# A change to a kernel

A Trainium2 kernel in raw Bass. Each change is traced through the code before it is run; then its result is given, and at the end why.

## The inputs

From the reference program:

~~~python
D_MODEL = 1024
BATCH = 1
SEQ = 512
DEPTH = 1
DEC_BATCH = 8
DEC_SEQ = 8
PAST_LEN = 2048
PAGE_SIZE = 128
A_GROUPS = ((128, 1), (512, 4), (2048, 16))
A_N_GROUPS = 3
A_HEADS = 8
A_HEAD_DIM = 64
A_WIDTH = A_HEADS * A_HEAD_DIM
A_STEPS = 128
A_BLOCK = 128
B_CHUNK = 128
B_GROUPS = 8
B_WIDTH = D_MODEL
B_GROUP_DIM = B_WIDTH // B_GROUPS
MOE_GROUPS = 4
MOE_EXPERTS_PER_GROUP = 4
MOE_EXPERTS = MOE_GROUPS * MOE_EXPERTS_PER_GROUP
MOE_TOP_K = 2
MOE_HIDDEN = 512
EPS = 1e-6
IN_COLS = 3 * A_N_GROUPS * A_WIDTH + 2 * B_WIDTH + 2 * D_MODEL
kernel_name = 'hybrid_dilated_attn_sgu_hmoe_step'
_drawn_inputs = setup_inputs
def setup_inputs(seed: int = 0) -> dict:
    key = jax.random.key(seed)
    ks = iter(jax.random.split(key, 40))
    def nrm(shape, scale):
        return jax.random.normal(next(ks), shape, jnp.float32) * scale
    L, D = DEPTH, D_MODEL
    x_prompt = nrm((BATCH, SEQ, D), 1.0)
    x_sample = nrm((DEC_BATCH, DEC_SEQ, D), 1.0)
    cache_kv_w128 = nrm((L, DEC_BATCH, min(A_GROUPS[0][0], PAST_LEN), 2, A_HEADS, A_HEAD_DIM), 1.0)
    cache_kv_w512 = nrm((L, DEC_BATCH, min(A_GROUPS[1][0], PAST_LEN), 2, A_HEADS, A_HEAD_DIM), 1.0)
    cache_kv_w2048 = nrm((L, DEC_BATCH, min(A_GROUPS[2][0], PAST_LEN), 2, A_HEADS, A_HEAD_DIM), 1.0)
    c_prompt = nrm((BATCH, D), 1.0)
    c_sample = nrm((DEC_BATCH, D), 1.0)
    return {
        'x_prompt': x_prompt,
        'x_sample': x_sample,
        'cache_kv_w128': cache_kv_w128,
        'cache_kv_w512': cache_kv_w512,
        'cache_kv_w2048': cache_kv_w2048,
        'c_prompt': c_prompt,
        'c_sample': c_sample,
        'w_ada': nrm((L, D, 6 * D), 0.5 * D ** -0.5),
        'b_ada': nrm((L, 6 * D), 0.02),
        'norm1_g': 1.0 + nrm((L, D), 0.05),
        'norm2_g': 1.0 + nrm((L, D), 0.05),
        'w_in': nrm((L, D, IN_COLS), D ** -0.5),
        'sgu_ln_g': 1.0 + nrm((L, B_WIDTH), 0.05),
        'sgu_ln_b': nrm((L, B_WIDTH), 0.02),
        'sgu_w': jnp.tril(nrm((L, B_GROUPS, B_CHUNK, B_CHUNK), B_CHUNK ** -0.5)),
        'sgu_b': 1.0 + nrm((L, B_GROUPS, B_CHUNK), 0.1),
        'w_pa': nrm((L, A_WIDTH, D), A_WIDTH ** -0.5),
        'w_pb': nrm((L, B_WIDTH, D), B_WIDTH ** -0.5),
        'w_o': nrm((L, D, D), D ** -0.5),
        'w_route_group': nrm((L, D, MOE_GROUPS), D ** -0.5),
        'b_route_group': nrm((L, MOE_GROUPS), 0.01),
        'w_route_expert': nrm((L, MOE_GROUPS, D, MOE_EXPERTS_PER_GROUP), D ** -0.5),
        'b_route_expert': nrm((L, MOE_GROUPS, MOE_EXPERTS_PER_GROUP), 0.01),
        'w_gate': nrm((L, MOE_EXPERTS, D, MOE_HIDDEN), D ** -0.5),
        'w_up': nrm((L, MOE_EXPERTS, D, MOE_HIDDEN), D ** -0.5),
        'w_down': nrm((L, MOE_EXPERTS, MOE_HIDDEN, D), MOE_HIDDEN ** -0.5),
        'normf_g': 1.0 + nrm((D,), 0.05),
        'w_ada_final': nrm((D, 2 * D), 0.5 * D ** -0.5),
        'b_ada_final': nrm((2 * D,), 0.02),
    }
def setup_inputs(seed=0):
    import zlib
    import numpy as np
    out = dict(_drawn_inputs(seed))
    spreads = {}
    factors = {'cache_kv_w128': 5.943,
     'cache_kv_w512': 2.905,
     'norm2_g': 3.394,
     'sgu_ln_b': 2.753,
     'sgu_b': 4.274,
     'b_route_group': 8.0,
     'b_route_expert': 8.0,
     'cache_kv_w2048': 4.329}
    for name, (base, spread) in spreads.items():
        noise = np.random.default_rng([zlib.crc32(name.encode()), seed]).standard_normal(out[name].shape)
        drawn = base * np.exp(spread * noise) if base else spread * noise
        out[name] = __import__('jax').numpy.asarray(drawn.astype(out[name].dtype))
    for name, factor in factors.items():
        out[name] = (out[name] * factor).astype(out[name].dtype)
    return out
~~~

## The kernel

This version passes the check below. Parts that the changes do not touch are left out, as marked.

~~~python
from contextlib import ExitStack
import numpy as np
import concourse.bass as bass
from concourse import mybir
F32 = mybir.dt.float32
F32R = mybir.dt.float32r
U32 = mybir.dt.uint32
ALU = mybir.AluOpType
ACT = mybir.ActivationFunctionType
AX = mybir.AxisListType
P = 128
D = 1024
KD = D // P
SEQ, NB, NT = 512, 8, 8
NS = NB * NT
TILES = 5
ROWS = [P] * 4 + [NS]
TOK = SEQ + NS
H, DH = 8, 64
AW = H * DH
# ... lines 21 to 23 left out
CH = 512
# ... lines 25 to 29 left out
SLOTS = 4
# ... lines 31 to 44 left out
    at = 0
# ... lines 46 to 115 left out
def copy_keys(tp, KT, kTs, wait_keys_read):
    def copy(eng, unit, b, x):
# ... lines 118 to 128 left out
        if tp.users[u] == "act":
            unit.activation(dst[:, :, 0:STEPS], src, ACT.Copy).then_inc(tp.done(u), 1)
# ... lines 131 to 133 left out
class Ring:
# ... lines 135 to 137 left out
        self.users, self.first = [], {}
    def stage(self, name, uses, user):
        self.first[name] = len(self.users)
        self.users += [user] * uses
    def bank(self, m):
        return self.banks[m % len(self.banks)]
    def wait_empty(self, pe, m):
        if m >= len(self.banks):
            self.wait_emptied(pe, m - len(self.banks))
    def wait_emptied(self, eng, m):
        user = self.users[m]
        eng.wait_ge(self.emptied[user], self.users[:m + 1].count(user))
    def wait_filled(self, eng, m):
        eng.wait_ge(self.filled, m + 1)
    def done(self, m):
        return self.emptied[self.users[m]]
def build(nc, t, out):
    ctx = ExitStack()
    with ctx:
        def sem(name):
            return ctx.enter_context(nc.semaphore(name))
# ... lines 159 to 161 left out
        HT0 = ring_w
        MIX0 = HT0 + 2 * KD * TOK
        WK0 = MIX0 + TILES * D
        KEPT0 = WK0 + WORK
        STAT0 = KEPT0 + 768 * 2 + 1536 + 2304
        base = -(-nc.sbuf_base // 32) * 32
# ... lines 168 to 171 left out
        def c_(name, rows=P):
            a, b = CST[name]
            return cst[0:rows, a:b]
        def shaped(v, shape):
            if len(shape) == 2:
                return v.rearrange("p (a b) -> p a b", a=shape[0])
            if len(shape) == 3:
                return v.rearrange("p (a b c) -> p a b c", a=shape[0], b=shape[1])
            if len(shape) == 4:
                return v.rearrange("p (a b c d) -> p a b c d", a=shape[0], b=shape[1], c=shape[2])
            return v
        def at(start, *shape):
            return shaped(arena[:, start:start + int(np.prod(shape))], shape)
        laid = {}
        def part(start, *shape):
            n = int(np.prod(shape))
            if (start, n) not in laid:
                laid[start, n] = nc.alloc_sbuf_tensor_at(f"part_{start}_{n}", [P, n], F32R, offset=base + 4 * start)
            return shaped(laid[start, n][:, :], shape)
        def parts(start, lo_start, *shape):
            return part(start, *shape), part(lo_start, *shape)
        def slot(n):
            return at((n % SLOTS) * SLOT, SLOT)
        def half_slot(n):
            first = (n % SLOTS) * SLOT
            return at(first, 4, CH), *parts(first + HALF, first, 4, CH)
        hT, hT_lo = parts(HT0, HT0 + KD * TOK, KD, TOK)
        h4_raw = at(HT0, KD, TOK)[:, :, SEQ:TOK]
        h4, h4_lo = parts(KEPT0, KEPT0 + KD * NS, KD, NS)
        mix = at(MIX0, TILES, D)
        qTs = kept[:, 0:768].rearrange("p (g j n) -> p g j n", g=3, j=4)
        kTs = kept[:, 768:1536].rearrange("p (g j n) -> p g j n", g=3, j=4)
# ... lines 204 to 210 stand in the diff
        ob4_raw = at(WK0, KD, TOK)[:, :, SEQ:TOK]
        sguw = at(WK0 + 12288, H, P)
        sguT = at(WK0 + 13312, H, P)
        sguTs = at(WK0 + 14336, H, NS)
        crow = at(MIX0, D)
        modrow = at(MIX0 + 1024, CH)
        modbias = at(MIX0 + 2048, CH)
        junk1 = at(MIX0 + 3072, D)
# ... lines 219 to 221 left out
        qT = at(MIX0 + 7168, 4, SEQ)
        kT = at(MIX0 + 9216, 4, SEQ)
# ... lines 224 to 285 left out
        ahead = [at(WK0 + 12288, 4, CH), at(TAIL0 + 2 * D, 4, CH)]
# ... lines 287 to 296 left out
        ss, rs, lnr = stat[:, 152:157], stat[:, 160:165], stat[:, 168:173]
# ... lines 298 to 302 left out
        const_in, x_in, c_in = sem("const_in"), sem("x_in"), sem("c_in")
        slot_in = [sem(f"slot_in{i}") for i in range(SLOTS)]
        mm_filled, mm_act, mm_dve = sem("mm_filled"), sem("mm_act"), sem("mm_dve")
        tp_filled, tp_act, tp_dve = sem("tp_filled"), sem("tp_act"), sem("tp_dve")
        act_step, dve_step, pool_step = sem("act_step"), sem("dve_step"), sem("pool_step")
        silu_done = sem("silu_done")
        hi_done, lo_done = sem("hi_done"), sem("lo_done")
        turned_hi = sem("turned_hi")
        row_out, mod_in = sem("row_out"), [sem(f"mod_in{n}") for n in range(2)]
        ada_read, ada_out = sem("ada_read"), sem("ada_out")
        samples_read = sem("samples_read")
        rowbias_in = [sem(f"rowbias_in{n}") for n in range(2)]
        q_zero, gain_used = sem("q_zero"), sem("gain_used")
        bias_zero, mix_out, mix_back = sem("bias_zero"), sem("mix_out"), sem("mix_back")
# ... lines 317 to 324 stand in the diff
        vnew_in = [sem(f"vnew_in{i}") for i in range(2)]
        q_spread, kt_read, s_max, s_exp, p_ready = (sem(n) for n in (
            "q_spread", "kt_read", "s_max", "s_exp", "p_ready"))
        def pair(name):
            return [sem(f"{name}{n}") for n in range(2)]
        half_in = [sem(f"half_in{n}") for n in range(MOE_SLOTS)]
        ahead_in = pair("ahead_in")
        idx_in, xg_in, dest_in, y_out = pair("idx_in"), pair("xg_in"), pair("dest_in"), pair("y_out")
        x_filled, x_hi, x_lo, gate_read, gate_filled, sg_done, up_read, up_filled, ac_done = (sem(n) for n in (
            "x_filled", "x_hi", "x_lo", "gate_read", "gate_filled", "sg_done", "up_read", "up_filled", "ac_done"))
        at_filled, at_hi, at_lo, y0_filled, y1_filled, y0_out, y1_out, e_hi, e_lo = (sem(n) for n in (
            "at_filled", "at_hi", "at_lo", "y0_filled", "y1_filled", "y0_out", "y1_out", "e_hi", "e_lo"))
        sq3, var3, sqrt3, y_done, y_final = (sem(n) for n in ("sq3", "var3", "sqrt3", "y_done", "y_final"))
        yg_in = [sem(f"yg_in{i}") for i in range(TILES)]
        x2_done, y_zero, y_zeroed, spread_done, y_gathered, y_gated = (sem(n) for n in (
            "x2_done", "y_zero", "y_zeroed", "spread_done", "y_gathered", "y_gated"))
        pool_turn = sem("pool_turn")
# ... lines 342 to 348 stand in the diff
        lgT_filled, lgT_out, before_done = sem("lgT_filled"), sem("lgT_out"), sem("before_done")
        hot_done, hot_filled, slot_ready = sem("hot_done"), sem("hot_filled"), sem("slot_ready")
        kv_out, abias_in, scored, exped, oin_in, lse_dif, lse_exp, oc_done = (
            sem(n) for n in ("kv_out", "abias_in", "scored", "exped",
                             "oin_in", "lse_dif", "lse_exp", "oc_done"))
# ... lines 354 to 364 stand in the diff
        mm.stage("u", 2 * TILES, "act")
        mm.stage("sgu", 2 * TILES, "dve")
        tp.stage("ob4", 2, "act")
        tp.stage("ob", 2 * (TILES - 1), "dve")
        mm.stage("gb", 2 * TILES, "act")
        mm.stage("pb", 2 * TILES, "dve")
        GT = [(g, i, [i - 1, i] if g == 0 and i else [i]) for g in range(3) for i in range(4)]
        for g in range(3):
            if g == 0:
                mm.stage("q0", TILES, "act")
            mm.stage(f"k{g}", TILES, "dve")
            mm.stage(f"w{g}", TILES, "act")
# ... lines 377 to 422 left out
        w_in, w_ada, w_adaf = t["w_in"][0], t["w_ada"][0], t["w_ada_final"]
        ADA_COLS = 4 * CH
        ada = [(w_ada, t["b_ada"][0], G) for G in range(3)] + [(w_adaf, t["b_ada_final"], 0)]
        QKV = 3 * 3 * AW
        stream, S0 = [], {}
# ... lines 428 to 434 left out
        def put_chunks(name, last, w, js, between=None):
            for j, pair_ in zip(js, last):
                for m, h in zip(pair_, halves(w, j)):
                    put(name, [m], h)
                    split[-1] = True
                    if between is not None:
                        put_ada(between, 1)
# ... lines 442 to 447 left out
        def projected(name, n=1):
            return [(bank_of(name, j, 0), mm.first[name] + TILES * j + TILES - 1) for j in range(n)]
        def tile_by_tile(name):
            last = projected(name, 2)
            return [(last[0][1],) * 2, last[1]]
        def quarters(m):
            return [(mm.bank(m)[64 * q:64 * q + NS, 256 * q:256 * q + 256], slice(256 * q, 256 * q + 256)) for q in range(2)]
        def put_ada(G, count):
            w, _, col = ada[G]
            for _ in range(count):
                k = len(S0.get(f"ada{G}", []))
# ... lines 459 to 465 stand in the diff
        for g in range(3):
            for j, x in enumerate("qkw"):
                put_chunks(f"{x}{g}", projected(f"{x}{g}"), w_in, [3 * j + g], between=g + 1)
            put_ada(g + 1, 2)
        caches = [t[f"cache_kv_w{w}"][0] for w in WINS]
        def keys_of(b, kv, g):
            c = caches[g][b].rearrange("(c r) kv h d -> c r kv (h d)", r=DILS[g])
            return c[:, 0:NC_CLS[g], kv, :]
        def kv_slots(b, kv, last):
            put(f"{'KV'[kv]}{b}", last, [(slice(0, 1), keys_of(b, kv, 0)), (slice(1, 5), keys_of(b, kv, 1))],
                [(slice(0, 8), keys_of(b, kv, 2))])
        for b in range(NB + 1):
# ... lines 478 to 487 left out
        slot_total, totals = [], [0] * SLOTS
# ... lines 489 to 510 left out
        def wait_slot_read(eng, n):
            last = slot_last[n]
            if isinstance(last, tuple):
                eng.wait_ge(ada_read if last[0] == "ada" else tp_filled, last[1] + 1)
            else:
                eng.wait_ge(mm_filled, last + 1)
# ... lines 517 to 523 left out
        def wait_keys_read(eng, n):
            b, x = divmod(n, XT)
            quad = [x < x1_ for _, x1_ in QUADS].index(True)
            if quad == 3:
                eng.wait_ge(mm_filled, mm.first[f"ss{b}"] + 1)
            else:
                eng.wait_ge(kt_read, 3 * b + quad + 1)
        def store_rows(eng, G):
            eng.wait_ge(ada_out, G + 1)
            for j in range(4):
                r, at_ = 4 * (G - 1) + j, 32 * j
                cols = slice((r % 6) * CH, (r % 6 + 1) * CH)
                eng.dma_start(modp[r // 6:r // 6 + 1, cols], row_a[at_:at_ + 1, :]).then_inc(row_out, 16)
                eng.dma_start(mods[r // 6].rearrange("(b t) n -> b t n", t=NT)[:, :, cols],
                              row_a[at_ + 1:at_ + 9, :].unsqueeze(1).to_broadcast([NB, NT, CH])).then_inc(row_out, 16)
        def load_modulation(eng, norm):
            eng.wait_ge(row_out, 32 * (8, 12)[norm])
            for v, which in enumerate((2, 0, 1)):
                cols = slice(v * D, (v + 1) * D)
                eng.dma_start(mod[:, which, 0, :], modp[norm:norm + 1, cols].partition_broadcast(P)).then_inc(mod_in[norm], 16)
# ... lines 544 to 549 stand in the diff
                if split[n]:
                    sp.dma_start(half_slot(n)[0], src).then_inc(slot_in[n % SLOTS], 16)
                else:
                    for part_, a in src if isinstance(src, list) else [(slice(0, src.shape[1]), src)]:
                        dst = slot(n).rearrange("p (k n) -> p k n", n=a.shape[-1])[:, part_, :]
                        sp.dma_start(dst, a).then_inc(slot_in[n % SLOTS], 16)
                for G in range(1, 4):
                    if n == S0[f"ada{G}"][-1] + SLOTS + 1:
                        store_rows(sp, G)
            def load(w, e, at_, h):
                src = w[bass.ds(e, 1)] if at_ < 4 else w[bass.ds(e, 1), :, h * CH:(h + 1) * CH]
                src = src.rearrange("a (k p) n -> p (a k) n", p=P)
                src = src[:, 4 * h:4 * h + 4, :] if at_ < 4 else src
                sp.dma_start(expert_half(at_ + h)[0], src).then_inc(half_in[at_ + h], 16)
            for at_ in range(3):
                last = max(n for n in range(N_SLOTS) if n % SLOTS == at_)
                wait_slot_read(sp, last)
                load(t[("w_gate", "w_up")[at_ // 2]][0], 0, at_ - at_ % 2, at_ % 2)
            sp.wait_ge(mm_filled, mm.first["wo"] + 2 * TILES)
            for h in range(2):
                load(t["w_down"][0], 0, 4, h)
            sp.wait_ge(mm_filled, mm.first["lgT"] + TILES - 1)
            load(t["w_up"][0], 0, 2, 1)
            def next_pair(w, at_, read, n, e):
                for h in range(2):
                    sp.wait_ge(read[h], n)
                    load(w, e, at_, h)
            gate1 = t["w_gate"][0][1].rearrange("(k p) n -> p k n", p=P)
            sp.dma_start(ahead[0], gate1[:, 0:4, :]).then_inc(ahead_in[0], 16)
            sp.wait_ge(h2_out, 16 * TILES)
            sp.dma_start(ahead[1], gate1[:, 4:8, :]).then_inc(ahead_in[1], 16)
            for par in range(2):
                sp.wait_ge(xg_in[par], 16)
# ... lines 583 to 595 left out
            for i in range(TILES):
                sp.wait_ge(y_done, i + 1)
                dst = out["y_prompt"][i * P:(i + 1) * P, :] if i < 4 else out["y_sample"]
                sp.dma_start(dst, x1[0:ROWS[i], i, :]).then_inc(y_final, 16)
            sp.wait_ge(y_final, 16 * TILES)
        @block.gpsimd
        def _(pool):
# ... lines 603 to 611 stand in the diff
                    c0 = col * ADA_COLS + j * CH
                    pool.dma_start(dst[32 * j:32 * j + 9, :], b[c0:c0 + CH].rearrange("(a n) -> a n", a=1
                                                                                     ).partition_broadcast(9)
                                   ).then_inc(signal, 16)
            def row_biases(G):
                if G == 1:
                    pool.memset(rowbias, 0.0).then_inc(rowbias_zero, 1)
                    pool.wait_ge(rowbias_zero, 1)
                if G == 3:
                    pool.wait_ge(ada_out, 2)
                load_biases(rowbias[:, (G - 1) % 2, :], G, rowbias_in[(G - 1) % 2])
            pool.memset(modbias, 0.0).then_inc(bias_zero, 1)
            pool.wait_ge(bias_zero, 1)
            load_biases(modbias, 0, bias_in)
# ... lines 626 to 631 stand in the diff
            pool.dma_start(lnb, t["sgu_ln_b"].partition_broadcast(P)).then_inc(ln_in, 16)
            def add_shift(i, x, shift, scaled, done):
# ... lines 634 to 642 stand in the diff
                pool.dma_start(yd[r * P:(r + 1) * P, :], zeros).then_inc(y_zeroed, 16)
            for i in range(TILES):
                add_shift(i, mix[:, i, :], lnb, vn_scaled, vn_done)
            pool.wait_ge(vn_done, TILES)
            pool.dma_start(out["sgu_v"], mix[0:NS, 4, :]).then_inc(vout, 16)
            for i in range(TILES):
                mm.wait_emptied(pool, bank_of("pb", 1, i))
                pool.dma_start(mixd[i * P:i * P + ROWS[i], :], mix[0:ROWS[i], i, :]).then_inc(mix_out, 16)
            for g in range(3):
                if g == 0:
                    pool.wait_ge(mm_filled, mm.first["pb"] + 10)
                row_biases(g + 1)
                for kind in ((0, 1), (2,), (3,))[g]:
                    if kind < 2:
                        if kind == 0:
                            pool.wait_ge(mm_filled, mm.first["pb"] + 10)
# ... lines 659 to 665 left out
                for part, src in ((0, kn), (1, vn)):
                    for i in range(4):
                        if g == 0 and i < 3:
                            continue
                        rows = kvp if g == 0 else rows_of(kvp, g, i)
                        pool.dma_start(rows[:, part * AW:(part + 1) * AW], src[:, i, :]).then_inc(kv_out, 16)
                pool.dma_start(kvs[:, 0:AW], kn[0:NS, 4, :]).then_inc(kv_out, 16)
                pool.dma_start(kvs[:, AW:2 * AW], vs[0:NS, g, :]).then_inc(kv_out, 16)
                for i in range(4):
                    if g == 2 and i == 3:
                        pool.wait_ge(mm_filled, mm.first["s23"] + 2)
# ... lines 677 to 685 left out
            for b in range(NB):
                if b >= 2:
                    pool.wait_ge(mm_filled, mm.first[f"so{b - 2}"] + 1)
# ... lines 689 to 691 left out
            pool.wait_ge(mm_filled, mm.first[f"ss{NB - 1}"] + 1)
            pool.dma_start(gain, t["norm2_g"].partition_broadcast(P)).then_inc(gain_in, 16)
# ... lines 694 to 699 left out
            pool.dma_start(brt[:, 0:4], t["b_route_group"].partition_broadcast(P)).then_inc(rt_in, 16)
            pool.dma_start(brt[:, 4:20], t["b_route_expert"].rearrange("a g e -> a (g e)").partition_broadcast(P)).then_inc(rt_in, 16)
            pool.wait_ge(row_out, 32 * 8)
            pool.dma_start(shift9[0:1, :], modp[0:1, D:2 * D]).then_inc(shift_in, 16)
            pool.dma_start(shift9[1:9, :], mods[0].rearrange("(b t) n -> b t n", t=NT)[:, 0, D:2 * D]).then_inc(shift_in, 16)
            tp.wait_filled(pool, tp.first[f"ot{NB - 1}"])
            pool.dma_start(mix[:, 0:4, :], mixd[0:SEQ].rearrange("(i p) n -> p i n", p=P)).then_inc(mix_back, 16)
            pool.dma_start(mix[0:NS, 4, :], mixd[SEQ:TOK]).then_inc(mix_back, 16)
            load_modulation(pool, 0)
            mm.wait_emptied(pool, mm.first["pa"] + 9)
            pool.dma_start(x1[:, 0:4, :], t["x_prompt"][0].rearrange("(i p) d -> p i d", p=P)).then_inc(x1_in, 16)
            pool.dma_start(x1[0:NS, 4, :], t["x_sample"].rearrange("b t d -> (b t) d")).then_inc(x1_in, 16)
# ... lines 712 to 715 left out
            pool.dma_start(gain, t["normf_g"].rearrange("(a n) -> a n", a=1).partition_broadcast(P)).then_inc(gain_in, 16)
            pool.wait_ge(h2_out, 16 * TILES)
            for e in range(3):
# ... lines 719 to 721 left out
                pool.indirect_dma_start(xg[:, e % 2, :], None, h2d, bass.IndirectOffsetOnAxis(
                    ap=slot_hot[:, e:e + 1], axis=0), bounds_check=TOK - 1, oob_is_err=False).then_inc(xg_in[e % 2], 16)
# ... lines 724 to 729 left out
            for par in range(2):
                pool.dma_start(yd[2 * TOK + par:2 * TOK + par + 1, :], h2d[par:par + 1, :]).then_inc(y_out[par], 16)
# ... lines 732 to 775 left out
        def _(pe):
            used = [0]
            def slot_wait(n):
                pe.wait_ge(slot_in[n % SLOTS], slot_total[n])
            def transposes(first, u, n, pieces):
                tp.wait_empty(pe, first + u)
                bank = tp.bank(first + u)
                for k, a in enumerate(pieces):
                    ins = nc.tensor.transpose(bank[0:a.shape[-1], k * n:k * n + a.shape[0]], a,
                                              c_("ident", a.shape[0])[:, 0:a.shape[0]])
                ins.then_inc(tp_filled, 1)
# ... lines 787 to 805 left out
            def project(name, lhs, j, g=0, ada_from=None, ahead=(None, None), at_=(1, 1), between=None):
                for half in range(2):
                    tiles = range(4) if paired(name, j) else range(TILES)
                    for i in tiles:
                        if i == at_[half] and ahead[half] is not None:
                            samples_product(*ahead[half], 1 - half)
                        half_product(name, lhs, j, g, half, i)
                        if between is not None:
                            between(half, i)
                    if ada_from is not None:
                        ada_step(g + 1, ada_from + half)
            def samples_product(name, j, lhs, half):
                n = S0[name][2 * j + half]
                slot_wait(n)
                raw, _, _ = half_slot(n)
                m = bank_of(name, j, 4)
                if half == 0:
                    mm.wait_empty(pe, m)
                for k in range(4):
                    for out_, cols in quarters(m):
                        ins = nc.tensor.matmul(out_, lhs[:, 4 * half + k, :], raw[:, k, cols],
                                               start=(half == 0 and k == 0), stop=(half == 1 and k == 3))
                ins.then_inc(samples_read if half == 0 else mm_filled, 1)
            def half_product(name, lhs, j, g, half, i):
# ... lines 830 to 835 left out
                for k in range(4):
                    hi, lo = ((x[:, 4 * half + k, SEQ:TOK] if i == 4 else perm(x[:, 4 * half + k, :], g, i))
                              for x in lhs) if i < 4 or name == "wo" else (h4[:, 4 * half + k, :], h4_lo[:, 4 * half + k, :])
                    three_passes(mm.bank(m)[0:ROWS[i], :], hi, lo, w_hi[:, k, :], w_lo[:, k, :],
                                 half == 0 and k == 0, half == 1 and k == 3)
                if half == 1:
                    tally(mm_filled)
            def turn_and_project(turned, src, name, lhs, ready):
                for i in range(TILES + 1):
                    if i < TILES:
                        ready(i)
# ... lines 847 to 878 stand in the diff
                transposes(tp.first["sgu"], half, P, [sguw[:, 4 * half + k, :] for k in range(4)])
            transposes(tp.first["sgu"], 2, H, [stat[0:H, 384:512]])
            tp.wait_emptied(pe, tp.first["sgu"] + 2)
            m = tp.first["rep"]
            tp.wait_empty(pe, m)
            nc.tensor.matmul(tp.bank(m)[0:NS, 0:NS], c_("rep", NT), sguT[0:NT, :, 0:NT], start=True, stop=True)
            nc.tensor.matmul(tp.bank(m)[0:NS, NS:NS + H], c_("rep", NT), sgubT[0:NT, :],
                             start=True, stop=True).then_inc(tp_filled, 1)
            project("u", H_PARTS, 0, ahead=(("u", 0, h4_raw), ("u", 1, h4_raw)), at_=(1, 2))
            project("u", H_PARTS, 1, ahead=(("u", 1, h4_raw), None))
            tp.wait_emptied(pe, tp.first["rep"])
            for i in range(TILES):
                pe.wait_ge(vn_done, i + 1)
                for half in range(2):
# ... lines 893 to 900 left out
                    ins.then_inc(mm_filled, 1)
# ... lines 902 to 918 left out
            def tile_scores(g, i, keys):
                for kk, kt in enumerate(keys):
                    for par in range(2):
# ... lines 922 to 928 left out
                        ins.then_inc(mm_filled, 1)
            def tile_values(g, i, keys):
# ... lines 931 to 947 left out
                ins.then_inc(mm_filled, 1)
# ... lines 949 to 951 left out
            for g in range(3):
# ... lines 953 to 972 left out
                if g < 2:
                    project(f"q{g + 1}", H_PARTS, 0, g=g + 1, ada_from=0, ahead=ahead_of(f"q{g + 1}", f"k{g + 1}"),
                            at_=(1, 3))
# ... lines 976 to 990 left out
                    nc.tensor.transpose(bank[:, g * P:(g + 1) * P], ssc[:, b % 2, g, 0:P], c_("ident"))
                pe.wait_ge(pn_ready, b + 1)
                nc.tensor.transpose(bank[0:3 * NT, 3 * P:4 * P], pnew, c_("ident")).then_inc(tp_filled, 1)
# ... lines 994 to 1100 left out
            nc.tensor.matmul(tp.bank(u)[:, 0:20], c_("selmod", 9)[:, 0:P], shift_lg9, start=True, stop=True)
            nc.tensor.matmul(tp.bank(u)[0:NS, 20:40], c_("selmod", 9)[:, P:P + NS], shift_lg9, start=True, stop=True
                             ).then_inc(tp_filled, 1)
# ... lines 1104 to 1153 left out
                    nc.tensor.matmul(ada_bank, c_("ident"), x1[:, 0, 0:CH], start=True, stop=True)
# ... lines 1155 to 1158 left out
            nc.tensor.matmul(tp.bank(m)[:, 0:80], c_("before"), mask.rearrange("p i e -> p (i e)"), start=True, stop=False)
# ... lines 1160 to 1176 left out
            ident = c_("ident")
# ... lines 1178 to 1252 left out
        def _(act):
            steps = [0]
            def own(ins):
                steps[0] += 1
                ins.then_inc(act_step, 1)
                act.wait_ge(act_step, steps[0])
# ... lines 1259 to 1263 left out
            def empty(ring, m, dst, n, func, scale=1.0, cols=CH, src=None):
                ring.wait_filled(act, m)
                nc.scalar.activation(dst, ring.bank(m)[0:n, 0:cols] if src is None else src, func,
                                     scale=scale).then_inc(ring.done(m), 1)
            parted = [0]
            def split_to(last):
                for n in range(parted[0], min(last + 1, N_SLOTS)):
                    if split[n]:
                        raw, hi, _ = half_slot(n)
                        act.wait_ge(slot_in[n % SLOTS], slot_total[n])
                        nc.scalar.activation(hi, raw, ACT.Copy).then_inc(hi_done, 1)
                    parted[0] = n + 1
            def turn_hi(first, u, n, dst):
                tp.wait_filled(act, first + u)
                nc.scalar.activation(dst, tp.bank(first + u)[:, 0:4 * n].rearrange("p (k n) -> p k n", k=4),
                                     ACT.Copy).then_inc(turned_hi, 1)
            def turn_in(first, u, n, dst):
                m = first + u
                empty(tp, m, dst, P, ACT.Copy, src=tp.bank(m)[:, 0:4 * n].rearrange("p (k n) -> p k n", k=4))
# ... lines 1283 to 1285 left out
            act.wait_ge(x_in, 32)
            act.wait_ge(stat_set, 1)
            for i in range(TILES):
                n = ROWS[i]
                if i:
                    act.wait_ge(sq_done, i)
                nc.scalar.activation(junk1[0:n, :], x0[0:n, i, :], ACT.Square,
# ... lines 1293 to 1311 stand in the diff
                    if i == 4 and paired(name, j):
                        empty_samples(bank_of(name, j, 4), dst[0:NS, 4, cols], func, scale)
                    else:
                        empty(mm, bank_of(name, j, i), dst[0:n, i, cols], n, func, scale)
            for j in range(2):
                split_to(S0["v"][3] + 2 * j)
                empty_tiles("v", j, mix, ACT.Gelu_apprx_tanh, slice(j * CH, (j + 1) * CH))
# ... lines 1319 to 1341 left out
            def exponentials(g, i, keys):
                nk, job, sc = len(keys), 4 * g + i, scs[i % 2]
                act.wait_ge(scored, job + 1)
                for hp in range(H):
                    ins = nc.scalar.activation(sc[:, hp, 0:nk * P], sc[:, hp, 0:nk * P], ACT.Exp,
                                               bias=oe[:, job % 3, AW + hp:AW + hp + 1],
                                               accum_out=oe[:, job % 3, AW + H + hp:AW + H + hp + 1])
                ins.then_inc(exped, 1)
            def turned(g, i, keys):
# ... lines 1351 to 1382 left out
            for b in range(NB + 2):
# ... lines 1384 to 1386 left out
                if b < NB:
                    for x in range(0, XT, 2):
                        key_copy(act, nc.scalar, b, x)
                    if b == 0:
                        act.wait_ge(lse_dif, 1)
                        nc.scalar.activation(fw, fw, ACT.Exp, scale=-1.0).then_inc(lse_exp, 1)
                if b >= 2:
                    u = tp.first[f"ot{b - 2}"]
                    tp.wait_filled(act, u)
                    nc.scalar.activation(oT[:, :, SEQ + (b - 2) * NT:SEQ + (b - 1) * NT],
                                         tp.bank(u)[:, 0:4 * NT].rearrange("p (j n) -> p j n", j=4),
                                         ACT.Copy).then_inc(tp_act, 1)
                if b < NB:
                    act.wait_ge(s_max, b + 1)
                    for g in range(3):
                        nc.scalar.activation(ssc[:, b % 2, g, :], ssc[:, b % 2, g, :], ACT.Exp,
                                             bias=snm[:, b % 2, g:g + 1],
# ... lines 1404 to 1426 left out
            def turned_z(i, half):
                ks = slice(4 * half, 4 * half + 4)
                turn_in(tp.first["z"], Z_ORDER.index((i, half)), ROWS[i],
                        zT[:, ks, i * P:(i + 1) * P] if i < 4 else zT_s[:, ks, :])
            def root(i):
# ... lines 1432 to 1437 left out
                nc.scalar.activation(rs[0:n, i:i + 1], ssb[0:n, i:i + 1], ACT.Sqrt, scale=1.0 / D,
                                     bias=vara[0:n, i:i + 1]).then_inc(sqrt2, 1)
# ... lines 1440 to 1475 left out
            def result(par, done, after, scale=1.0):
                act.wait_ge(y_out[par], after * 16)
                for c, (filled, out_) in enumerate(((y0_filled, y0_out), (y1_filled, y1_out))):
                    act.wait_ge(filled, done + 1)
                    nc.scalar.activation(yb[:, par, c * CH:(c + 1) * CH], psum[:, 5 + c, :], ACT.Copy,
                                         scale=scale).then_inc(out_, 1)
# ... lines 1482 to 1495 left out
            def ahead_high(h):
                act.wait_ge(ahead_in[h], 16)
                act.wait_ge((gate_read, gate_filled)[h], 1)
                nc.scalar.activation(expert_half(h)[1], ahead[h], ACT.Copy).then_inc(e_hi, 1)
# ... lines 1500 to 1524 left out
            for i in range(TILES):
# ... lines 1526 to 1531 left out
                nc.scalar.activation(rs[0:n, i:i + 1], rs[0:n, i:i + 1], ACT.Sqrt).then_inc(sqrt3, 1)
        @block.vector
        def _(dve):
            steps = [0]
            def own(ins):
                steps[0] += 1
                ins.then_inc(dve_step, 1)
                dve.wait_ge(dve_step, steps[0])
            V = nc.vector
            parted, turned_by_act = [0], [0]
            def split_to(last):
                for n in range(parted[0], min(last + 1, N_SLOTS)):
                    if split[n]:
                        raw, hi, lo = half_slot(n)
                        dve.wait_ge(hi_done, halves_to[n])
                        wait_samples_read(dve, n)
                        V.tensor_tensor(lo, raw, hi, ALU.subtract).then_inc(lo_done, 1)
                    parted[0] = n + 1
            def turn_lo(first, u, n, hi, lo, copies=1):
                turned_by_act[0] += copies
                dve.wait_ge(turned_hi, turned_by_act[0])
                V.tensor_tensor(lo, tp.bank(first + u)[:, 0:4 * n].rearrange("p (k n) -> p k n", k=4), hi,
                                ALU.subtract).then_inc(tp_dve, 1)
            def turn_tile_lo(name, i, hi, lo):
                for half in range(2):
                    ks, cols = slice(4 * half, 4 * half + 4), slice(i * P, i * P + ROWS[i])
                    turn_lo(tp.first[name], 2 * i + half, ROWS[i], hi[:, ks, cols], lo[:, ks, cols])
            V.memset(stat[:, 152:256], 1.0).then_inc(stat_set, 1)
            dve.wait_ge(stat_set, 1)
            own(V.memset(cT, 0.0))
            m = tp.first["c"]
# ... lines 1563 to 1596 stand in the diff
                tp.wait_filled(dve, m)
                V.tensor_tensor(sguT[:, 4 * half:4 * half + 4, :], tp.bank(m)[:, :].rearrange("p (g n) -> p g n", g=4),
                                c_("tril").unsqueeze(1).to_broadcast([P, 4, P]), ALU.mult).then_inc(tp_dve, 1)
            m = tp.first["sgu"] + 2
            tp.wait_filled(dve, m)
            V.tensor_copy(sgubT, tp.bank(m)[:, 0:H]).then_inc(tp_dve, 1)
            for i in (4, 0, 1, 2, 3):
# ... lines 1604 to 1617 left out
            V.tensor_tensor(sguTs[0:NS].rearrange("p g (b t) -> p g b t", b=NB),
                            tp.bank(m)[0:NS, 0:NS].rearrange("p (g t) -> p g t", g=H).unsqueeze(2).to_broadcast([NS, H, NB, NT]),
                            c_("blkt", NS).rearrange("p (b t) -> p b t", b=NB).unsqueeze(1).to_broadcast([NS, H, NB, NT]),
                            ALU.mult).then_inc(tp_dve, 1)
# ... lines 1622 to 1624 left out
            for i in range(TILES):
# ... lines 1626 to 1630 left out
                V.tensor_tensor(v, v, lng[0:n, :], ALU.mult).then_inc(vn_scaled, 1)
            split_to(S0["gb"][1])
            for i in range(TILES):
                n = ROWS[i]
                for half in range(2):
# ... lines 1636 to 1643 left out
                    ins.then_inc(mm_dve, 1)
            split_to(S0["gb"][2])
            dve.wait_ge(y_zeroed, 16 * (2 * TOK // P))
# ... lines 1647 to 1651 left out
            for j in range(2):
                split_to(S0["pb"][1 + 2 * j])
                for i in tile_order("pb", j):
# ... lines 1655 to 1663 left out
                    ins.then_inc(mm_dve, 1)
            def add_bias(g, i, keys):
# ... lines 1666 to 1668 left out
                for kk in range(nk):
                    for par in range(2):
# ... lines 1671 to 1673 left out
                        V.tensor_tensor(sc[:, 4 * par:4 * par + 4, kk * P:(kk + 1) * P],
                                        mm.bank(m)[:, :].rearrange("p (j n) -> p j n", j=4),
                                        abias[:, kind, 4 * par:4 * par + 4, :], ALU.add).then_inc(mm_dve, 1)
# ... lines 1677 to 1864 left out
            own(V.tensor_tensor(fold, c_("ident")[:, 0:20], c_("ident")[:, 32:52], ALU.add))
            own(V.tensor_tensor(fold, fold, c_("ident")[:, 64:84], ALU.add))
            own(V.tensor_tensor(fold, fold, c_("ident")[:, 96:116], ALU.add))
# ... lines 1868 to 2026 left out
                    V.tensor_scalar(spread[:, k, i, :], c_("ident"), w[:, i:i + 1], None, ALU.mult)
# ... lines 2028 to 2084 left out
~~~

## The check

Each version is built for the chip and then run in the instruction-level simulator with its race detector on. The run must end, and the outputs must be finite and agree with the reference within bounds. A version can fail by a data race, a semaphore race, a deadlock, NaN or inf, wrong values, a read of memory that it has not written, or a refusal by the build. The simulator fills memory that was never written with NaN and refuses most reads of bytes that still belong to an earlier tile.

## Change 1, to the kernel above

~~~diff
--- before.py
+++ after.py
@@ -204,7 +204,10 @@
         vs = kept[:, 1536:3072].rearrange("p (g n) -> p g n", g=3)
         oT = kept[:, 3072:5376].rearrange("p (j n) -> p j n", j=4)
         mod = at(WK0, 3, 2, D)
-        gain1 = at(WK0 + 4096, D)
+        gain_rows, gainT = at(WK0 + 4096, P)[0:KD, :], at(WK0 + 4096 + P, KD)
+        modT = at(WK0 + 4096 + P + KD, 2, KD, 9)
+        h_raw = at(HT0 + KD * TOK, KD, TOK)
+        h_part, h_part_lo = ([part(HT0 + (v * KD + k) * TOK, SEQ) for k in range(KD)] for v in range(2))
         lng, lnb = at(WK0 + 5120, D), at(WK0 + 6144, D)
         x0 = at(WK0 + 7168, TILES, D)
         obT, obT_lo = parts(WK0, KEPT0, KD, TOK)
@@ -317,8 +320,10 @@
         bias_in, rowbias_zero = sem("bias_in"), sem("rowbias_zero")
         o_out = [sem(f"o_out{i}") for i in range(3)]
         stat_set = sem("stat_set")
-        gain_in, sq_done, var_done, sqrt_done, hn_done = (sem(n) for n in (
-            "gain_in", "sq_done", "var_done", "sqrt_done", "hn_done"))
+        gain_in, sq_done, var_done, sqrt_done, x_scaled = (sem(n) for n in (
+            "gain_in", "sq_done", "var_done", "sqrt_done", "x_scaled"))
+        h_set, h_hi, h_lo, h4_set, h4_hi, h4_lo_set = (sem(n) for n in (
+            "h_set", "h_hi", "h_lo", "h4_set", "h4_hi", "h4_lo_set"))
         sgu_in, ln_in, lnvar, lnsqrt, vn_done, vout = (sem(n) for n in (
             "sgu_in", "ln_in", "lnvar", "lnsqrt", "vn_done", "vout"))
         sb_in, pn_ready = sem("sb_in"), sem("pn_ready")
@@ -342,7 +347,7 @@
         x1_in, x1_done, h2_done, rt_in, rt_exp_in, rt_exp, mask_done, rows_done, zero_out, tok_out = (
             sem(n) for n in ("x1_in", "x1_done", "h2_done", "rt_in", "rt_exp_in", "rt_exp", "mask_done", "rows_done",
                              "zero_out", "tok_out"))
-        hn_scaled, vn_scaled = sem("hn_scaled"), sem("vn_scaled")
+        vn_scaled = sem("vn_scaled")
         sq2, var2, sqrt2 = sem("sq2"), sem("var2"), sem("sqrt2")
         h2_out, wrt_zero, shift_in = sem("h2_out"), sem("wrt_zero"), sem("shift_in")
         z_done, sqa = pair("z_done"), sem("sqa")
@@ -354,11 +359,9 @@
         mm = Ring([psum[:, b, :] for b in range(5)], mm_filled, mm_act, mm_dve)
         ada_bank = psum[:, 5, :]
         tp = Ring([psum[:, b, :] for b in (6, 7)], tp_filled, tp_act, tp_dve)
-        tp.stage("c", 1, "dve")
-        for s in range(2):
-            mm.stage(f"shift{s}", 2, "act")
-            mm.stage(f"scale{s}", 2, "dve")
-        tp.stage("h", 2 * TILES, "dve")
+        tp.stage("c", 2, "dve")
+        tp.stage("h", 2 * TILES, "act")
+        tp.stage("mod", 1, "dve")
         mm.stage("v", 2 * TILES, "act")
         tp.stage("sgu", 3, "dve")
         tp.stage("rep", 1, "dve")
@@ -459,7 +462,7 @@
                 put(f"ada{G}", [("ada", KD * G + k)],
                     w[k * P:(k + 1) * P, col * ADA_COLS:(col + 1) * ADA_COLS].unsqueeze(1))
         put_ada(0, KD)
-        put_chunks("v", tile_by_tile("v"), w_in, [QKV // CH + 2 + j for j in range(2)])
+        put_chunks("v", projected("v", 2), w_in, [QKV // CH + 2 + j for j in range(2)])
         put_chunks("u", projected("u", 2), w_in, [QKV // CH + j for j in range(2)])
         put_chunks("gb", projected("gb", 2), w_in, [QKV // CH + 6 + j for j in range(2)])
         put_chunks("pb", projected("pb", 2), t["w_pb"][0], range(2))
@@ -544,6 +547,8 @@
                 eng.dma_start(mod[0:NS, which, 1, :], mods[norm, :, cols]).then_inc(mod_in[norm], 16)
         @block.sync
         def _(sp):
+            sp.dma_start(x0[:, 0:4, :], t["x_prompt"][0].rearrange("(i p) d -> p i d", p=P)).then_inc(x_in, 16)
+            sp.dma_start(x0[0:NS, 4, :], t["x_sample"].rearrange("b t d -> (b t) d")).then_inc(x_in, 16)
             for n, src in enumerate(stream):
                 if n >= SLOTS:
                     wait_slot_read(sp, n - SLOTS)
@@ -603,9 +608,7 @@
             pool.dma_start(crow[0:1, :], t["c_prompt"]).then_inc(c_in, 16)
             pool.dma_start(crow[1:1 + NB, :], t["c_sample"]).then_inc(c_in, 16)
             pool.dma_start(cst[:, :], t["consts"]).then_inc(const_in, 16)
-            pool.dma_start(x0[:, 0:4, :], t["x_prompt"][0].rearrange("(i p) d -> p i d", p=P)).then_inc(x_in, 16)
-            pool.dma_start(x0[0:NS, 4, :], t["x_sample"].rearrange("b t d -> (b t) d")).then_inc(x_in, 16)
-            pool.dma_start(gain1, t["norm1_g"].partition_broadcast(P)).then_inc(gain_in, 16)
+            pool.dma_start(gain_rows, t["norm1_g"].rearrange("a (k p) -> (a k) p", p=P)).then_inc(gain_in, 16)
             def load_biases(dst, G, signal):
                 _, b, col = ada[G]
                 for j in range(4):
@@ -626,6 +629,7 @@
             pool.dma_start(slots_d, t["empty_slots"]).then_inc(zero_out, 16)
             pool.dma_start(tok_u.rearrange("p k i a -> p (k i a)"), t["token_places"]).then_inc(zero_out, 16)
             pool.wait_ge(zero_out, 32)
+            pool.wait_ge(slot_in[S0["v"][1] % SLOTS], slot_total[S0["v"][1]])
             pool.dma_start(sguw, t["sgu_w"][0].rearrange("g t s -> t g s")).then_inc(sgu_in, 16)
             pool.dma_start(stat[0:H, 384:512], t["sgu_b"][0]).then_inc(sgu_in, 16)
             pool.dma_start(lng, t["sgu_ln_g"].partition_broadcast(P)).then_inc(ln_in, 16)
@@ -634,9 +638,7 @@
                 n = ROWS[i]
                 pool.wait_ge(scaled, i + 1)
                 nc.gpsimd.tensor_tensor(x[0:n, :], x[0:n, :], shift[0:n, :], ALU.add).then_inc(done, 1)
-            mm.wait_emptied(pool, mm.first["shift1"] + 1)
-            for i in range(TILES):
-                add_shift(i, x0[:, i, :], mod[:, 0, i // 4, :], hn_scaled, hn_done)
+            mm.wait_filled(pool, mm.first["v"])
             nc.gpsimd.memset(zeros, 0.0).then_inc(y_zero, 1)
             pool.wait_ge(y_zero, 1)
             for r in range(2 * TOK // P):
@@ -847,32 +849,40 @@
                         for half in range(2):
                             transposes(tp.first[turned], 2 * i + half, ROWS[i],
                                        [src[0:ROWS[i], i, (4 * half + k) * P:(4 * half + k + 1) * P] for k in range(4)])
-                    if i == TILES and name == "v":
-                        tp.wait_emptied(pe, tp.first[turned] + 2 * TILES - 1)
-                        samples_product("v", 1, h4_raw, 0)
                     if i:
                         for half in range(2):
                             tp.wait_emptied(pe, tp.first[turned] + 2 * (i - 1) + half)
                             half_product(name, lhs, 0, 0, half, i - 1)
-            def spread_rows(rows):
+            def turn_rows(rows):
+                m = tp.first["mod"]
                 pe.wait_ge(ada_out, 1)
-                for s in range(2):
-                    w = (P, NS)[s]
-                    for j in range(4):
-                        m = mm.first[f"shift{s}"] + j
-                        mm.wait_empty(pe, m)
-                        r = slice(32 * j, 32 * j + 9)
-                        nc.tensor.matmul(mm.bank(m)[0:w, :], c_("selmod")[r, s * P:s * P + w], rows[r, :],
-                                         start=True, stop=True).then_inc(mm_filled, 1)
+                tp.wait_empty(pe, m)
+                for q in range(4):
+                    ins = nc.tensor.transpose(tp.bank(m)[:, q * P:(q + 1) * P], rows[:, q * P:(q + 1) * P], c_("ident"))
+                ins.then_inc(tp_filled, 1)
             pe.wait_ge(const_in, 16)
             pe.wait_ge(silu_done, 1)
             transposes(tp.first["c"], 0, 9, [crow[0:9, k * P:(k + 1) * P] for k in range(KD)])
             tp.wait_emptied(pe, tp.first["c"])
+            pe.wait_ge(gain_in, 16)
+            transposes(tp.first["c"], 1, KD, [gain_rows])
             for k in range(KD):
                 ada_step(0, k)
-            spread_rows(modrow)
+                if k >= KD - TILES:
+                    i = k - (KD - TILES)
+                    pe.wait_ge(x_scaled, i + 1)
+                    for half in range(2):
+                        transposes(tp.first["h"], 2 * i + half, ROWS[i],
+                                   [x0[0:ROWS[i], i, (4 * half + q) * P:(4 * half + q + 1) * P] for q in range(4)])
+            turn_rows(modrow)
             H_PARTS = (hT, hT_lo)
-            turn_and_project("h", x0, "v", H_PARTS, lambda i: pe.wait_ge(hn_done, i + 1))
+            def rows_ready(half, i):
+                if half == 0 and i == 3:
+                    pe.wait_ge(h4_lo_set, 1)
+                if half == 0 and i == 4:
+                    pe.wait_ge(h_lo, KD)
+            pe.wait_ge(h_lo, KD // 2)
+            project("v", H_PARTS, 0, ahead=(None, ("v", 1, h4_raw)), at_=(4, 4), between=rows_ready)
             project("v", H_PARTS, 1, ahead=(("v", 1, h4_raw), ("u", 0, h4_raw)))
             pe.wait_ge(sgu_in, 32)
             for half in range(2):
@@ -1293,19 +1303,22 @@
                                      accum_out=ss[0:n, i:i + 1]).then_inc(sq_done, 1)
             act.wait_ge(var_done, 1)
             nc.scalar.activation(rs, rs, ACT.Sqrt).then_inc(sqrt_done, 1)
-            for s in range(2):
-                w = (P, NS)[s]
-                for j in range(2):
-                    m = mm.first[f"shift{s}"] + j
-                    empty(mm, m, mod[0:w, 0, s, j * CH:(j + 1) * CH], w, ACT.Copy)
-            split_to(S0["v"][3])
             for i in range(TILES):
                 for half in range(2):
-                    if i < 4:
-                        turn_hi(tp.first["h"], 2 * i + half, P, hT[:, 4 * half:4 * half + 4, i * P:(i + 1) * P])
-                    else:
-                        turn_hi(tp.first["h"], 2 * i + half, NS, h4_raw[:, 4 * half:4 * half + 4, :])
-                        turn_hi(tp.first["h"], 2 * i + half, NS, h4[:, 4 * half:4 * half + 4, :])
+                    ks = slice(4 * half, 4 * half + 4)
+                    turn_in(tp.first["h"], 2 * i + half, ROWS[i],
+                            h_raw[:, ks, i * P:(i + 1) * P] if i < 4 else h4_raw[:, ks, :])
+            split_to(S0["v"][0])
+            tp.wait_emptied(act, tp.first["mod"])
+            for k in range(KD):
+                x = h_raw[:, k, 0:SEQ]
+                own(nc.scalar.activation(x, x, ACT.Identity, scale=modT[:, 1, k, 0:1], bias=modT[:, 0, k, 0:1]))
+                nc.scalar.activation(h_part[k], x, ACT.Copy).then_inc(h_hi, 1)
+                if k == KD // 2 - 1:
+                    act.wait_ge(h4_set, 1)
+                    nc.scalar.activation(h4, h4_raw, ACT.Copy).then_inc(h4_hi, 1)
+                    split_to(S0["v"][1])
+            split_to(S0["v"][3])
             def empty_tiles(name, j, dst, func, cols, scale=1.0):
                 for i in tile_order(name, j):
                     n = ROWS[i]
@@ -1563,34 +1576,44 @@
             dve.wait_ge(const_in, 16)
             tp.wait_filled(dve, m)
             V.tensor_copy(cT[:, :, 0:9], tp.bank(m)[:, 0:KD * 9].rearrange("p (k n) -> p k n", n=9)).then_inc(tp_dve, 1)
+            tp.wait_filled(dve, m + 1)
+            V.tensor_copy(gainT, tp.bank(m + 1)[:, 0:KD]).then_inc(tp_dve, 1)
             dve.wait_ge(sq_done, TILES)
             V.tensor_scalar(rs, ss, 1.0 / D, EPS, ALU.mult, ALU.add).then_inc(var_done, 1)
             dve.wait_ge(sqrt_done, 1)
             own(V.reciprocal(rs, rs))
+            for i in range(TILES):
+                n = ROWS[i]
+                V.tensor_scalar(x0[0:n, i, :], x0[0:n, i, :], rs[0:n, i:i + 1], None, ALU.mult).then_inc(x_scaled, 1)
             dve.wait_ge(bias_in, 64)
             dve.wait_ge(ada_read, KD)
             V.tensor_tensor(modrow, ada_bank, modbias, ALU.add).then_inc(ada_out, 1)
-            dve.wait_ge(gain_in, 16)
-            for s in range(2):
-                w = (P, NS)[s]
-                for j in range(2):
-                    m = mm.first[f"scale{s}"] + j
-                    mm.wait_filled(dve, m)
-                    col = slice(j * CH, (j + 1) * CH)
-                    V.scalar_tensor_tensor(out=mod[0:w, 1, s, col], in0=mm.bank(m)[0:w, :], scalar=1.0,
-                                           in1=gain1[0:w, col], op0=ALU.add, op1=ALU.mult).then_inc(mm_dve, 1)
-            mm.wait_emptied(dve, mm.first["scale1"] + 1)
-            for i in range(TILES):
-                n, s = ROWS[i], i // 4
-                V.scalar_tensor_tensor(out=x0[0:n, i, :], in0=x0[0:n, i, :], scalar=rs[0:n, i:i + 1],
-                                       in1=mod[0:n, 1, s, :], op0=ALU.mult, op1=ALU.mult).then_inc(hn_scaled, 1)
-                if i:
-                    turn_tile_lo("h", i - 1, hT, hT_lo)
-                if i < 2:
-                    split_to(S0["v"][i])
-            for half in range(2):
-                ks = slice(4 * half, 4 * half + 4)
-                turn_lo(tp.first["h"], 2 * (TILES - 1) + half, NS, h4[:, ks, :], h4_lo[:, ks, :], copies=2)
+            m = tp.first["mod"]
+            tp.wait_filled(dve, m)
+            turned = tp.bank(m).rearrange("p (q v n) -> p v q n", q=4, v=4)
+            for c in range(2):
+                ks = slice(4 * c, 4 * c + 4)
+                V.scalar_tensor_tensor(out=modT[:, 1, ks, :], in0=turned[:, 2 + c, :, 0:9], scalar=1.0,
+                                       in1=gainT[:, ks].unsqueeze(2).to_broadcast([P, 4, 9]), op0=ALU.add, op1=ALU.mult)
+                ins = V.tensor_copy(modT[:, 0, ks, :], turned[:, c, :, 0:9])
+            ins.then_inc(tp_dve, 1)
+            split_to(S0["v"][0])
+            def rows_low(k):
+                dve.wait_ge(h_hi, k + 1)
+                V.tensor_tensor(h_part_lo[k], h_raw[:, k, 0:SEQ], h_part[k], ALU.subtract).then_inc(h_lo, 1)
+            for k in range(KD // 2):
+                rows_low(k)
+            tp.wait_emptied(dve, tp.first["mod"])
+            tp.wait_emptied(dve, tp.first["h"] + 2 * TILES - 1)
+            rows4 = h4_raw.rearrange("p k (b t) -> p k b t", b=NB)
+            shift4, scale4 = (modT[:, v, :, 1:9].unsqueeze(3).to_broadcast([P, KD, NB, NT]) for v in range(2))
+            own(V.tensor_tensor(rows4, rows4, scale4, ALU.mult))
+            V.tensor_tensor(rows4, rows4, shift4, ALU.add).then_inc(h4_set, 1)
+            dve.wait_ge(h4_hi, 1)
+            V.tensor_tensor(h4_lo, h4_raw, h4, ALU.subtract).then_inc(h4_lo_set, 1)
+            split_to(S0["v"][1])
+            for k in range(KD // 2, KD):
+                rows_low(k)
             split_to(S0["u"][0])
             for half in range(2):
                 m = tp.first["sgu"] + half
~~~

### Trace

1. Hunks in order.
- 204: `gain1` goes. `gain_rows` (WK0+4096, 128 words), `gainT` (+4224, 8) and `modT` (+4232, 144) are added. `h_raw` sits at HT0+KD·TOK, on the bytes of `hT_lo`. `h_part[k]` and `h_part_lo[k]` are new F32R tensors over row k of `hT` and `hT_lo`.
- 317, 342: new semaphores `x_scaled`, `h_set`, `h_hi`, `h_lo`, `h4_set`, `h4_hi`, `h4_lo_set`; `hn_done` and `hn_scaled` are removed.
- 354: tp uses are c 0-1 (dve), h 2-11 (act), mod 12 (dve), sgu 13-15. The mm shift/scale stages go, so v starts at 0.
- 459: v slot releases come from `projected`.
- 544, 603: the x0 loads move to SP; gain is loaded as [8,128].
- 626, 634: pool gains a slot wait before `sguw`; `zeros` waits on the first v fill.
- 847: PE transposes gain, scaled x0 and `modrow`, then runs `project("v",…,0)`.
- 1293, 1563: ACT and DVE apply the modulation after the transpose.

2. tp ring, with banks 6 and 7 alternating. Use 0 goes to bank 6 and is emptied by the cT copy (tp_dve=1). Use 1 goes to bank 7 and is emptied by the gainT copy (tp_dve=2), before DVE's `sq_done` wait. Use 2 needs tp_dve≥1 and use 3 needs tp_dve≥2. Use 4 needs tp_act≥1, use 7 needs tp_act≥4, and use 11 needs tp_act≥8. Mod (12) needs tp_act≥9 and is released at tp_dve=3. Use 13 needs tp_act≥10 and use 14 needs tp_dve≥3. Increments and counts agree.

3. Is there a cycle? PE at k=3..7 waits `x_scaled` ≥1..5. DVE raises these after `own(V.reciprocal(rs, rs))` and before `dve.wait_ge(ada_read, KD)`, so they do not depend on PE. ACT's `turn_in` follows its Sqrt and needs only tp_filled.
ACT's `split_to(S0["v"][0])` needs stream entry 8, which waits on ada_read ≥5, given at k=4. At k=3, ACT waits `h4_set`. DVE reaches that after `rows_low(0..3)`, which needs h_hi≥4, and ACT raises h_hi=4 just before its wait.
PE needs h_lo≥4, then `h4_lo_set`, then h_lo≥8. Slots v0..v3 are entries 8..11 and depend only on ada reads. No cycle is formed.

4. modT values. `modrow` rows 32j+r hold chunk j (0,1 shift; 2,3 scale). Transpose q puts column q·128+p on partition p, at offset q·128+32j+r. The view `(q v n)` with q=4, v=4, n=32 gives `turned[:, v, q, r]`. Chunk c covers d=c·512+q·128+p, so k=4c+q, which matches `ks`.
Scale is (1+turned[2+c])·gainT[p,k], and gainT[p,k]=g[k·128+p]. The old code also transposed from PSUM via full-bank reads, and the modrow partitions outside 0:9 of each block of 32 only reach columns that are never read. One tensor input is in PSUM, as the PSUM page allows.

5. modT ordering. Only the last `tensor_copy` increments. The queue is strict FIFO, and ACT and DVE both wait tp_dve≥3 before reading. DVE's read of `gainT` follows its own write with `own(V.reciprocal…)` in between. `modT` ends at word 4376, below `lng` at 5120, so there is no overlap.

6. `h_raw` same-engine hazards on ACT. `turn_in` for use 9 (i=3, half 1) writes `h_raw[:, 4:8, 384:512]` and signals tp_act=8. Use 8 writes `h_raw[:, 0:4, 384:512]` (tp_act=7). ACT then reads `h_raw[:, k, 0:SEQ]` after `tp.wait_emptied(act, tp.first["mod"])` (tp_dve≥3).
Does that order the writes? DVE's release follows `tp.wait_filled(dve, 12)`, and PE filled 12 only after tp_act≥9. The chain therefore covers uses 2..10, which include every h_raw write. The copy to `h_part[k]` follows `own(...)`.

7. In-place low part. `h_part_lo[k]` is at HT0+(8+k)·576 with 512 words, the same bytes as `h_raw[:, k, 0:SEQ]`. DVE waits h_hi≥k+1, by which point ACT has finished reading the row. The slot split `V.tensor_tensor(lo, raw, hi…)` has the same aliasing form, elementwise at identical addresses.

8. h4 path. `h4_raw` is columns 512:576 of each `hT` row, and `h_part[k]` covers only 0:512, so they are disjoint. DVE waits tp_act≥10 and tp_dve≥3, multiplies under `own`, adds, and raises `h4_set`. ACT copies to `h4` (`h4_hi`), then DVE writes `h4_lo` (`h4_lo_set`). Samples take columns 1:9 of modT per batch b, matching crow rows 1..8.

9. PE reads in project v, j=0. Half 0 reads k=0..3 after h_lo≥4, which implies h_hi≥4. `between(0,3)` waits `h4_lo_set` before tile 4, and `between(0,4)` waits h_lo≥8 before half 1. If v0 were `paired`, `tiles` would be range(4) and the second wait would never run. `paired` is left out, but `at_=(4, 4)` fires the needed `samples_product("v",1,h4_raw,0)` at half 1, i=4, consistent with five tiles on banks 0-4. That call's `mm.wait_empty` lands on a bank chosen by `bank_of`, which is left out; it comes after tiles 0..3 were tallied, and ACT empties those after `split_to(S0["v"][3])`.

10. Names. PE reads `hT` and `hT_lo`, tensors part_HT0_4608 and its twin. Who writes them under those names now? Nobody before the first v matmul: the old `turn_hi` and `turn_lo` wrote `hT` and `hT_lo` directly, and the new writers are `h_part[k]` and `h_part_lo[k]`, separate `alloc_sbuf_tensor_at` tensors on the same bytes.
The passing code writes each `parts` operand under the name PE reads (`half_slot` hi/lo, `h4`). It also reads `h4_raw` through `arena`, written through `arena`. The check refuses most reads of bytes that still belong to another tile. The first `three_passes` read of `hT[:, 0, 0:128]` meets bytes last written as `h_part[0]`. The bytes hold the right values, so only the ownership rule is at stake.
Against this, the slot ring already rewrites one byte range under `arena` and `part` names in turn, but there each read uses its last writer's name. That pattern does not close this read.

11. Removed waits.
- Pool's `zeros` memset now follows mm_filled≥1, which comes after all PE reads of the scaled x0 and `modrow` and after the modT reads (h_lo≥8). The place of `zeros` is left out.
- `sguw` at WK0+12288 starts exactly where x0 ends (7168+5120).
- ACT's Square reads of x0 precede DVE's in-place scale through `sq_done`≥5.
- `gain_in` still receives 16 first.
- Slot v0's release is now after tile 4 of half 1, at or after its last read.

12. Weighing. The semaphore counts, order and values close at steps 2-9. The one open item is step 10: `hT` and `hT_lo` are read before any write under their own names. This occurs on every schedule, at the first v matmul. The forecast is a refused read of bytes held by another tile. A pass remains possible if ownership follows addresses only.

Verdict before the run: it reads memory that it has not written, or goes out of bounds (chance of passing: 42 in 100).

### Result

The version read memory that it had not written, or went out of bounds.

~~~text
RuntimeError: Attempt to read data for sbuf tensor part_16384_4608_49 (id: 8) accessed memory that's potentially conflicting with
  - part_16384_512_53 (line 189, 
~~~

## Trying a fix

Step 10 found it: `part_16384_4608` is `hT`, 8·576 words at HT0 = 16384, and `part_16384_512` is `h_part[0]`; the message is cut after "line 189,". One repaired line makes both lists slices of `hT` and `hT_lo`, since the low twins carry the same slip.

~~~diff
--- before.py
+++ after.py
@@ -208,5 +208,5 @@
         modT = at(WK0 + 4096 + P + KD, 2, KD, 9)
         h_raw = at(HT0 + KD * TOK, KD, TOK)
-        h_part, h_part_lo = ([part(HT0 + (v * KD + k) * TOK, SEQ) for k in range(KD)] for v in range(2))
+        h_part, h_part_lo = ([x[:, k, 0:SEQ] for k in range(KD)] for x in (hT, hT_lo))
         lng, lnb = at(WK0 + 5120, D), at(WK0 + 6144, D)
         x0 = at(WK0 + 7168, TILES, D)
~~~

Rows are now written under the names that PE reads, at the same addresses, shapes and dtype, so no wait or space total changes. Ownership by bytes leaves later `h_raw` rows readable while `hT_lo` is filled; the old kernel already mixed `h4_raw` with `hT`. The remaining risk is a later fault hidden by this refusal, likely around the left-out `paired`, `bank_of` or `zeros`. Chance of passing: 82 in 100.

The patched version was refused by the build.

~~~text
DOES NOT COMPILE: (TensorTensor: I-7970)Source Kernel "kernel:"File "kernel.py",line 1603 [INTERNAL_ERROR] [NCC_IBIR228] State buffer allocation failed: total size of tensors that need to be allocated in state buffer to execute I-7970 exceeds state buffer per-partition capacity.
Total accessed bytes per partition: 243688
Tensor details:
arena: 206816 Bytes per Partition and total of: 26472448 Bytes in SB
part_16384_4608_49: 18432 Bytes per Partition and total of: 2359296 Bytes in SB
part_20992_4608_50: 18432 Bytes per Partition and total of: 2359296 Bytes in SB
SB partition size: 229376
[cut]
~~~

### A second try, on top of the first

The first try's cause stands untested, because the build refused before any run; its patch fell short. For TensorTensor I-7970 the message adds whole tensors: `arena` 206816, `part_16384_4608_49` 18432 and `part_20992_4608_50` 18432. With 8 more bytes not itemised that is 243688, above 229376. The instruction is the one in `rows_low`: `h_part_lo[k]` and `h_part[k]` now name full `hT_lo` and `hT`, while `h_raw` names `arena`. The former 512-word parts kept that sum small enough. This repair keeps the names that PE reads and takes `arena` out of this instruction. Declaring `h_raw` as its own F32 tensor on the same bytes gives three tensors of 18432. Its writers, `turn_in` and the in-place Identity, and all its readers use `h_raw`. Reusing `hT_lo` would put raw values in an F32R tensor.

~~~diff
--- before.py
+++ after.py
@@ -207,5 +207,6 @@
         gain_rows, gainT = at(WK0 + 4096, P)[0:KD, :], at(WK0 + 4096 + P, KD)
         modT = at(WK0 + 4096 + P + KD, 2, KD, 9)
-        h_raw = at(HT0 + KD * TOK, KD, TOK)
+        h_raw = shaped(nc.alloc_sbuf_tensor_at("h_raw", [P, KD * TOK], F32,
+                                               offset=base + 4 * (HT0 + KD * TOK))[:, :], (KD, TOK))
         h_part, h_part_lo = ([x[:, k, 0:SEQ] for k in range(KD)] for x in (hT, hT_lo))
         lng, lnb = at(WK0 + 5120, D), at(WK0 + 6144, D)
~~~

The subtraction now names 55296 bytes of tensors, and the in-place Identity names `arena` plus 18432, 225248, still under 229376. Every `h_raw` byte read is written under that name first, and `h4_raw` stays in `arena` on other bytes. No wait changes. The risks are a limit on a further instruction, and a fault at run time that neither earlier message could show. Chance of passing: 82 in 100.

The patched version passed the check.

The run confirms the two patches together. The patched version was not run on a chip. Ownership is now consistent, but the patch only quiets the check: the values, addresses and waits are as before. It gives up the row tensors and `h_raw` as an `arena` view. The first forecast's "no wait or space total changes" is false for space: the whole tensors that one subtraction names grew past the limit. No other printed place needs mending.

## Why change 1 failed

The rule comes from the check's description and its first message: for most reads, bytes must be read through the tensor that last wrote them. Before the change `turn_hi` and `turn_lo` wrote `hT` and `hT_lo` directly, and took their input from PSUM. The build's refusal of the first try adds a second rule, which change 1 itself did not break: the whole tensors that one instruction names must together fit a partition. The patches leave the addresses and the `h_hi` and `h_lo` waits unchanged, so change 1 failed by the tensor names alone.

The trace in hindsight. Step 10 decided it, naming the right pair. Step 12's doubt, "if ownership follows addresses only", is settled: ownership follows the tensor name. Step 4 has one false clause, "The old code also transposed from PSUM via full-bank reads": the removed `spread_rows` ran matmuls on the nine-row slices `rows[r, :]`; the read of all 128 partitions of `modrow` is new, and the patched version keeps it. Step 5's reliance on queue order for the `modT` writes also stands unchanged in the patched version. Step 9 rested on the left-out `paired` and `bank_of`, step 11 on the left-out place of `zeros`. Step 11's last line, that slot v0's release "is now after tile 4 of half 1", is false: `tile_by_tile` gave both halves of the first chunk that release, while `projected` gives the first half `bank_of(name, j, 0)`, the bank of tile 0, which is filled in half 1 and so still after the slot's last read in half 0; the patched version keeps this. Step 3's "so they do not depend on PE" is too strong: DVE first waits for tp uses 0 and 1, which PE fills before its loop over k, so no cycle follows. The trace did not weigh the size of the tensors that one instruction names, which decided the first try.

To carry over. When a change adds `alloc_sbuf_tensor_at` tensors over bytes that an existing tensor covers, check for each reader that the last write to those bytes went through the same tensor it reads. Equal addresses and correct waits do not satisfy the simulator's ownership check. When merging names again, add up the whole tensors that each instruction names, since the build bounds that sum.
